# A change to a kernel

A Trainium2 kernel in raw Bass. Each change is traced through the code before it is run; then its result is given, and at the end why.

## The inputs

From the reference program:

~~~python
D_MODEL = 1024
BATCH = 1
SEQ = 256
DEPTH = 1
HEAD_DIM = 64
D_MIX = D_MODEL
GDN_HEADS = (D_MIX // 2) // HEAD_DIM
GDN_WIDTH = GDN_HEADS * HEAD_DIM
SWA_Q_HEADS = (D_MIX - GDN_WIDTH) // HEAD_DIM
SWA_KV_HEADS = 2
SWA_GROUP = SWA_Q_HEADS // SWA_KV_HEADS
SWA_WIDTH = SWA_Q_HEADS * HEAD_DIM
SWA_KV_WIDTH = SWA_KV_HEADS * HEAD_DIM
WINDOW = 128
CONV_WIDTH = 4
CHUNK = 64
D_FF = ((8 * D_MODEL // 3 + 255) // 256) * 256
PROJ_WIDTH = 4 * GDN_WIDTH + 2 * GDN_HEADS + SWA_WIDTH + 2 * SWA_KV_WIDTH
EPS = 1e-6
DEPTH_2 = 2
N_MIXERS = 2
N_HEADS = 16
HEAD_DIM_2 = D_MODEL // N_HEADS
CONV_WIDTH_2 = 3
BRANCHES = ((128, 1), (512, 4), (2048, 16))
NUM_BUCKETS = 32
MAX_DISTANCE = 2048
D_FF_2 = ((8 * D_MODEL // 3 + 255) // 256) * 256
NEG_INF = -1e30
_drawn_inputs = setup_inputs
def setup_inputs(seed=0):
    out = dict(first_inputs(seed))
    for name, value in second_inputs(seed + 1).items():
        if name != "x":
            out[name + "_2"] = value
    return out
def setup_inputs(seed=0):
    import zlib
    import numpy as np
    out = dict(_drawn_inputs(seed))
    spreads = {}
    factors = {'q_norm_w': 3.393, 'k_norm_w': 3.835, 'rel_bias_2': 3.025, 'sinks': 6.881}
    for name, (base, spread) in spreads.items():
        noise = np.random.default_rng([zlib.crc32(name.encode()), seed]).standard_normal(out[name].shape)
        drawn = base * np.exp(spread * noise) if base else spread * noise
        out[name] = __import__('jax').numpy.asarray(drawn.astype(out[name].dtype))
    for name, factor in factors.items():
        out[name] = (out[name] * factor).astype(out[name].dtype)
    return out
~~~

## The kernel

This version passes the check below. Parts that the changes do not touch are left out, as marked.

~~~python
from contextlib import ExitStack
import numpy as np
import concourse.bass as bass
from concourse import mybir
F32, F32R = mybir.dt.float32, mybir.dt.float32r
ALU, ACT, AX = mybir.AluOpType, mybir.ActivationFunctionType, mybir.AxisListType
P = 128
T = 256
TT = T // P
HALF = P // 2
D = 1024
KD = D // P
FF = 2816
JF = FF // 256
HD = 64
EPS = 1e-6
BIG = 1e30
# ... lines 18 to 24 stand in the diff
EARLY_BLOCKS = 1
W_IN, W_OUT = 0, 11
FFN_BASE = [15, 64, 113]
CONV_BASE, CONV_OUT = 48, 60
QKV_BASE, ATT_OUT = 97, 109
N_WEIGHTS = 146
MOD_START = (0, 8, 16, 20, 24)
# ... lines 32 to 38 stand in the diff
STREAM_ORDER += list(zip([r for r in range(N_WEIGHTS + MOD_TOTAL) if r not in {q for q, _, _ in STREAM_ORDER}],
                         ["mod"] * MOD_TOTAL, range(MOD_TOTAL)))
STREAM_ORDER.sort()
GATES_LAST = {6: 8, 7: 9, 8: 10, 9: 6, 10: 7}
ROW_OF = {(kind, n): r for r, kind, n in STREAM_ORDER}
LOADS = [(kind, n, ROW_OF[kind, GATES_LAST.get(n, n) if kind == "w" else n])
         for _, kind, n in STREAM_ORDER if kind == "w" or n >= MOD_START[1]]
LOAD_AT = {(kind, n): i for i, (kind, n, _) in enumerate(LOADS)}
# ... lines 47 to 50 left out
def gate_block(f, j):
    return FFN_BASE[f] + max(3 * j - 1, 0)
def down_block(f, j):
    return FFN_BASE[f] + 3 * j + (4 if j < JF - 1 else 2)
def steps_of_pe():
    at, n = {}, 0
    for w in range(FFN_BASE[0]):
        n += 1
        at[w] = n
    for f, (mixer, count) in enumerate(((CONV_BASE, 16), (QKV_BASE, 16), (N_WEIGHTS, 0))):
        for j in range(JF):
# ... lines 62 to 64 left out
            at[gate_block(f, j)] = at[gate_block(f, j) + 1] = n
# ... lines 66 to 69 left out
        at[down_block(f, JF - 1)] = n
# ... lines 71 to 75 left out
BY_FEATURES = ((0, 0), (0, 1), (1, 0), (1, 1))
BY_TOKENS = ((0, 0), (1, 0), (0, 1), (1, 1))
ROWED = (0, 1, 2, 4)
def slots():
    at = {w: w % 3 for w in range(FFN_BASE[0])}
    for f, mixer in enumerate((CONV_BASE, QKV_BASE, N_WEIGHTS)):
        for j in range(JF):
            at[gate_block(f, j)] = 3 * (j % 2)
            at[gate_block(f, j) + 1] = 3 * (j % 2) + 1
            at[down_block(f, j)] = 2 if j < JF - 1 else 3
# ... lines 86 to 94 left out
    out, at = {}, 0
# ... lines 96 to 105 left out
BIG_INDEX = {n: i for i, (n, _) in enumerate(BIG_LIST)}
BIG_BANKS = [0, 1, 2] * 2 + [0, 1] + [3, 2, 0, 1] * 3 + [3, 2, 0] + [1, 0, 2, 1]
def big_reads(upto, engine):
    return sum(e == engine for _, e in BIG_LIST[:upto + 1])
class Semaphores:
    def __init__(self, new):
# ... lines 112 to 131 left out
        self.mod_ready = new("mod_ready")
        self.dve_step = new("dve_step")
# ... lines 134 to 152 left out
        self.x_ready = new("x_ready")
# ... lines 154 to 157 left out
        self.rstd_ready = new("rstd_ready")
        self.t_ready = new("t_ready")
# ... lines 160 to 209 left out
        self.o_copied = new("o_copied")
# ... lines 211 to 250 left out
def build(nc, stream, x_in, consts_in, vectors_in, gab_in, t5_onehot, t5_log, rel_bias, out):
    t5_scratch = nc.dram_tensor("t5_scratch", (16, 384), F32, kind="Internal")
    with ExitStack() as ctx:
# ... lines 254 to 265 left out
        zero_r = sb("zero_r", [P, 512], F32R)
# ... lines 267 to 272 left out
        a2 = sb("a2", [P, 8])
# ... lines 274 to 294 left out
        with ExitStack() as one:
# ... lines 296 to 303 left out
            inv_b = p1("inv_b", [P, 4 * 4 * P])
# ... lines 305 to 318 left out
            os_ = p1("out_stat", [P, 3, TT * 8])
            rb = p1("rel_bias_sb", [32, 16])
            c_columns = p1("c_columns", [P, 8, 32])
        sc1 = nt[:, 0:6, :].rearrange("p a b -> p (a b)").rearrange("p (h c) -> p h c", h=4)
        eg = pT1[:, :, :].rearrange("p a b -> p (a b)")[:, 0:512].rearrange("p (a b) -> p a b", a=4)
        flat = lambda b: b.rearrange("p a b -> p (a b)")
# ... lines 325 to 331 stand in the diff
        t5r = XT[0:16, 1, 0:384]
        DT = X
        kT, qT, kbT = kqb[:, 0:4, :], kqb[:, 4:8, :], kqb[:, 8:12, :]
        head_sq = [X[:, w, :] for w in range(4)] + [qkT[:, w, :] for w in range(3)]
        vT = inv_p[:, 0:1024].rearrange("p (a b) -> p a b", a=4)
        pad = inv_p[:, 1024:1024 + 2 * 259].rearrange("p (a b) -> p a b", a=2)
        cacc = XT[:, 0, :]
        u0, vn, r1 = inv_b[:, 0:512], inv_b[:, 512:1024], inv_b[:, 1024:1536]
        S1 = inv_b[:, 1536:1792]
# ... lines 341 to 343 left out
        sc_other = inv_b[:, 320:1856].rearrange("p (h c) -> p h c", h=4)
        soft_other = inv_b[:, 1856:1904].rearrange("p (a b) -> p a b", a=6)
# ... lines 346 to 370 left out
        B = [ctx.enter_context(nc.psum_tensor(f"bank{i}", [P, 512], F32)) for i in range(4, 8)]
# ... lines 372 to 425 left out
        def _(sp):
            def load(i):
                if i >= RING:
                    kind, n, _ = LOADS[i - RING]
# ... lines 430 to 460 left out
        def _(pool):
            pool.memset(c_columns[:, :, :], 0.0).then_inc(s.pool_zeroed, 1)
            pool.memset(zero_r[:, :].bitcast(F32), 0.0).then_inc(s.pool_zeroed, 1)
# ... lines 464 to 502 left out
            pool.wait_ge(s.x_ready, 8)
# ... lines 504 to 509 left out
        def _(act):
# ... lines 511 to 521 left out
            def hi(w):
                r = weight_load(w)
                act.wait_ge(raw_landed[r % RING], (r // RING + 1) * 16)
                if FORMER[w] is not None:
                    act.wait_ge(s.block_used, STEP[FORMER[w]])
                act.activation(high_of(w), raw_of(r), ACT.Copy).then_inc(s.hi_ready, 1)
            def squares(n):
                link(act.activation(root_tmp[:, :], ones, ACT.Sqrt))
                for m in range(KD):
                    if n:
                        act.wait_ge(s.x_ready, 8 * (n - 1) + m + 1)
                    elif m % 4 == 0:
                        act.wait_ge(s.x_upper_loaded if m else s.x_lower_loaded, 16)
                    act.activation(nt[:, m, :], x[:, m, :], ACT.Square).then_inc(s.squared, 1)
            def root(n):
                act.wait_ge(s.inv_ready, n + 1)
                act.activation(rms[:, :], inv[:, :], ACT.Sqrt).then_inc(s.rms_ready, 1)
                if n in (2, 4):
                    act.wait_ge(s.rstd_ready, ROWED.index(n) + 1)
                    act.activation(rrow[:, :], B[3][:, 256:512], ACT.Copy).then_inc(s.row_copied, 1)
            def h_high(n, ks=range(KD)):
                for k in ks:
                    act.wait_ge(s.t_ready, 8 * n + k + 1)
# ... lines 545 to 565 left out
            hi(1)
# ... lines 567 to 580 left out
            for w in range(6):
                hi(w + 2)
# ... lines 583 to 608 left out
            hi(8)
# ... lines 610 to 613 left out
            hi(9)
# ... lines 615 to 617 left out
            hi(10)
# ... lines 619 to 630 left out
            hi(11)
# ... lines 632 to 671 left out
            for gi in range(4):
                act.wait_ge(s.xtr_ready, gi + 1)
                act.activation(X[:, gi, :].rearrange("p (i lo hi) -> p i lo hi", lo=4, hi=32),
                               big(f"tr{gi}")[:, :].rearrange("p (i hi lo) -> p i lo hi", lo=4, hi=32), ACT.Copy).then_inc(s.x_copied, 1)
            for l in range(1, NEXP):
# ... lines 677 to 683 left out
                if l == 3:
                    exps(1, sc_other, range(2))
                    hi(12)
# ... lines 687 to 699 left out
            hi(13)
# ... lines 701 to 707 left out
            for par in range(2):
                rows = slice(64 * par, 64 * par + 64)
                act.activation(oT[rows, :, 0:P], B[2 + par][rows, :].rearrange("p (a b) -> p a b", a=4), ACT.Copy).then_inc(s.o_copied, 1)
# ... lines 711 to 713 left out
            for par in range(2):
                rows = slice(64 * par, 64 * par + 64)
                act.activation(oT[rows, :, P:T], B[par][rows, :].rearrange("p (a b) -> p a b", a=4), ACT.Copy).then_inc(s.o_copied, 1)
            act.wait_ge(s.o_copied, 4)
            act.activation(osq, oT, ACT.Square).then_inc(s.o_squared, 1)
            act.wait_ge(s.o_inv, 1)
            act.activation(os_[:, 2, :], os_[:, 1, :], ACT.Sqrt).then_inc(s.o_rms, 1)
            for i in range(2):
                act.wait_ge(s.o_gated, i + 1)
                act.activation(h_hi[:, 2 * i:2 * i + 2, :], oT[:, 2 * i:2 * i + 2, :], ACT.Copy).then_inc(s.o_hi_done, 1)
            hi(14)
            hi(15)
            hi(16)
            def silu(f, j, t):
                act.wait_ge(s.block_used, STEP[f, j, t])
                if f + j:
                    act.wait_ge(s.hid_ready, TT * (JF * f + j - 1) + t + 1)
                act.activation(sg[:, T * t:T * t + T], B[t][:, 0:256], ACT.Silu,
                               scale=rms[:, t:t + 1] if f else 1.0).then_inc(s.silu_ready, 1)
            def hid_high(f, j):
                act.wait_ge(s.ht_ready, JF * f + j + 1)
                act.activation(hid_parts(j)[0].rearrange("p a b -> p (a b)"), B[2][:, :], ACT.Copy).then_inc(s.hid_hi_ready, 1)
# ... lines 736 to 744 left out
            def turn(n):
                link(act.activation(root_tmp[:, :], ones, ACT.Sqrt))
                for k in range(KD):
                    act.wait_ge(s.x_turned, 4 * (n - 2) + k // 2 + 1)
                    act.activation(normed(n)[0][:, k, :], turned(n, k), ACT.Identity, scale=norm_scale[n][:, k:k + 1]).then_inc(s.h_hi_ready, 1)
                    if k == 3:
                        for i in range(3):
                            square_piece(n, i, *BY_FEATURES[i])
                square_piece(n, 3, *BY_FEATURES[3])
                root(n)
            def ffn(f, following):
# ... lines 756 to 758 left out
                    squares(1)
                    root(1)
                    h_high(1)
                for j in range(JF):
                    if j:
# ... lines 764 to 777 stand in the diff
                    silu(f, j, 1)
                    if f != 1 and j in (8, 9):
                        spread(f, j - 8)
                    if j == JF - 1 and following:
                        hi(following + 1)
                    if j:
                        hid_high(f, j)
                if following:
                    hi(following + 2)
            ffn(0, CONV_BASE)
            turn(2)
            for i in range(4):
                w = CONV_BASE + 3 * i
                if i == 0:
                    hi(w + 3)
                hi(w + 4)
                hi(w + 5)
                hi(w + 6)
                act.wait_ge(s.by_ready, i + 1)
                act.activation(o_hi[:, 2 * i:2 * i + 2, :], yb, ACT.Copy).then_inc(s.by_hi, 1)
            hi(FFN_BASE[1])
            hi(FFN_BASE[1] + 1)
# ... lines 800 to 802 left out
            for i in range(5):
                w, a = QKV_BASE + 3 * i, i + 1
                if i == 0:
                    hi(w + 3)
                if i < 4:
                    hi(w + 4)
                if i:
                    exps(a, sc2)
                if i < 4:
                    hi(w + 5)
                    hi(w + 6)
# ... lines 814 to 819 left out
            hi(FFN_BASE[2])
            hi(FFN_BASE[2] + 1)
# ... lines 822 to 834 left out
        def _(dve):
# ... lines 836 to 840 left out
            def lo(w):
                dve.wait_ge(s.hi_ready, w)
                dve.tensor_tensor(low_of(w), raw_of(weight_load(w)), high_of(w), ALU.subtract).then_inc(s.lo_ready, 1)
            def accumulate(m):
                r = mod_load(m)
                part = max(i for i in range(4) if MOD_START[i] <= m)
                k = m - MOD_START[part]
                mod_acc = mod_accs[part]
                dve.wait_ge(raw_landed[r % RING], 16 * (r // RING + 1))
                if k:
                    dve.wait_ge(s.mod_accumulated, m - MOD_START[1])
                if part < 2:
                    new = mod_acc_first if k < FIRST_BLOCKS else mod_acc
                    old = mod_acc_first if k <= FIRST_BLOCKS else mod_acc
                    if k == 0:
                        dve.tensor_scalar(new, raw[:, r % RING, :], c_act[:, 0:1], None, ALU.mult).then_inc(s.mod_accumulated, 1)
                    else:
                        dve.scalar_tensor_tensor(out=new, in0=raw[:, r % RING, :], scalar=c_act[:, k:k + 1],
                                                 in1=old, op0=ALU.mult, op1=ALU.add).then_inc(s.mod_accumulated, 1)
                    return
                lower, upper = raw[:, r % RING, 0:BLOCK // 2], raw[:, r % RING, BLOCK // 2:]
                if k == 0:
                    link(dve.tensor_scalar(mod_acc, lower, c_act[:, 0:1], None, ALU.mult))
                else:
                    link(dve.scalar_tensor_tensor(out=mod_acc, in0=lower, scalar=c_act[:, 2 * k:2 * k + 1],
                                                  in1=mod_acc, op0=ALU.mult, op1=ALU.add))
                dve.scalar_tensor_tensor(out=mod_acc, in0=upper, scalar=c_act[:, 2 * k + 1:2 * k + 2],
                                         in1=mod_acc, op0=ALU.mult, op1=ALU.add).then_inc(s.mod_accumulated, 1)
            def modulation(part):
                dve.wait_ge(s.mod_summed, part)
                m0 = MOD_COLS[part] // P
                n = (16, 16, 8, 8)[part]
                b0 = V_AT["b_ada"][0] + m0
                ins = dve.tensor_tensor(mods[:, m0:m0 + n], mod_bank[part][:, 480:480 + n], vec[:, b0:b0 + n], ALU.add)
                if part % 2 == 0:
                    link(ins)
                    ins = dve.scalar_tensor_tensor(out=a2[:, :], in0=mods[:, 32:40], scalar=1.0, in1=vecs("norm2"),
                                                   op0=ALU.add, op1=ALU.mult)
                ins.then_inc(s.mod_ready, 1)
# ... lines 880 to 889 left out
            def first_scales(half):
                c, at = slice(4 * half, 4 * half + 4), 480 + 8 * half
                dve.wait_ge(s.rows_summed, 2 * half + 1)
                link(dve.tensor_tensor(a1[:, c], STAT[:, at:at + 4], b_scale[:, c], ALU.add))
                dve.tensor_tensor(a1[:, c], a1[:, c], vecs("norm1")[:, c], ALU.mult).then_inc(s.mod_ready, 1)
            def first_shifts(half):
                c, at = slice(4 * half, 4 * half + 4), 484 + 8 * half
                dve.wait_ge(s.rows_summed, 2 * half + 2)
                dve.tensor_tensor(mods[:, c], STAT[:, at:at + 4], vecs("b_ada")[:, c], ALU.add).then_inc(s.mod_ready, 1)
                dve.wait_ge(s.mod_ready, 2 * half + 2)
            def h_parts_2():
                dve.wait_ge(s.rstd_ready, 2)
                rstd = B[3][:, 256:512]
                def scaled(k):
                    dve.scalar_tensor_tensor(out=nt[:, k, :], in0=x[:, k, :], scalar=a2[:, k:k + 1],
                                             in1=rstd, op0=ALU.mult, op1=ALU.mult).then_inc(s.t_ready, 1)
                def low(k):
                    dve.wait_ge(s.h_hi_ready, 8 + k + 1)
                    dve.scalar_tensor_tensor(out=normed(1)[1][:, k, :], in0=nt[:, k, :], scalar=shift2[:, k:k + 1],
                                             in1=normed(1)[0][:, k, :], op0=ALU.add, op1=ALU.subtract).then_inc(s.h_lo_ready, 1)
                for k in range(KD):
                    scaled(k)
                    if k >= 1:
                        low(k - 1)
                low(KD - 1)
            def residual(last):
                for m in range(KD):
                    if m < KD - 2:
                        dve.wait_ge(s.acc_tile_done, m // 2 + 1)
                    else:
                        dve.wait_ge(s.block_used, last + 1)
                    dve.scalar_tensor_tensor(out=x[:, m, :], in0=acc[:, 256 * m:256 * m + 256], scalar=gate1[:, m:m + 1], in1=x[:, m, :],
                                             op0=ALU.mult, op1=ALU.add).then_inc(s.x_ready, 1)
            dve.wait_ge(s.vectors_loaded, 16)
            dve.wait_ge(s.c_act, 2)
            link(dve.tensor_scalar(qk_w[:, :], vecs("qn_w"), HD ** -0.5, None, ALU.mult))
            link(dve.tensor_copy(sink2[:, :, 0], vecs("sinks")))
            link(dve.tensor_copy(sink2[:, :, 1], vecs("sinks")))
            link(dve.tensor_scalar(b_scale[:, :], vecs("b_ada")[:, 8:16], 1.0, None, ALU.add))
            inverse_mean(0)
# ... lines 930 to 948 left out
            lo(1)
# ... lines 950 to 958 left out
            for w in range(6):
# ... lines 960 to 964 left out
                lo(w + 2)
# ... lines 966 to 1020 left out
            lo(8)
            at = MOD_START[1]
            accumulate(at)
# ... lines 1024 to 1027 left out
            lo(9)
# ... lines 1029 to 1038 left out
            accumulate(at)
            at += 1
            lo(10)
            accumulate(at)
# ... lines 1043 to 1061 left out
                wait_big(f"G{gi}")
                big_read(f"G{gi}", dve.tensor_tensor(four(DT[:, gi, :]), four(big(f"G{gi}")[:, :]),
                                                     Gcol.unsqueeze(2).broadcast_to([P, 4, P]), ALU.subtract))
                wait_read(f"G{gi}")
                dve.tensor_tensor(four(DT[:, gi, :]), four(DT[:, gi, :]), future.unsqueeze(1).broadcast_to([P, 4, P]),
                                  ALU.add).then_inc(s.d_shifted, 1)
# ... lines 1068 to 1073 stand in the diff
                big_read(f"kk{gi}", dve.tensor_tensor(AT[:, gi, :], big(f"kk{gi}")[:, :], DT[:, gi, :], ALU.mult))
            dve.wait_ge(s.head_sums, 2)
            link(dve.tensor_scalar(ss[:, 0, :], STAT[:, 96:116], 1.0 / HD, EPS, ALU.mult, ALU.add))
            dve.reciprocal(ss[:, 1, :], ss[:, 0, :]).then_inc(s.head_inv, 1)
            for gi in range(4):
                wait_big(f"qk{gi}")
# ... lines 1080 to 1092 left out
            for _ in range(EARLY_BLOCKS):
                accumulate(at)
                at += 1
            lo(W_OUT)
# ... lines 1097 to 1136 left out
            for l in range(1, NEXP):
# ... lines 1138 to 1155 left out
                if l == 4:
                    softmax_div(0, sc1)
                    lo(W_OUT + 1)
                if l == 5:
                    softmax_inverse(1)
                    softmax_div(1, sc_other)
# ... lines 1162 to 1169 stand in the diff
                dve.tensor_tensor(corner, corner, B[2 + p][0:HALF, :].rearrange("p (q c) -> p q c", c=HALF),
                                  ALU.subtract).then_inc(s.xt_ready, 1)
            accumulate(at)
            at += 1
            pv_low(1, A[0], h_lo[:, 6:8, :], h_hi[:, 6:8, :])
# ... lines 1175 to 1180 stand in the diff
                dve.tensor_tensor(v4(r1, par), v4(vb[:, 1, :], par), B[par][:, 0:256].rearrange("p (i e) -> p i e", e=HD),
                                  ALU.subtract).then_inc(s.r_done, 1)
            for _ in range(OUTPUT_BLOCKS):
                accumulate(at)
                at += 1
            dve.wait_ge(s.o_sums, 1)
# ... lines 1187 to 1192 left out
                dve.wait_ge(s.gates_ready, 1)
                dve.tensor_tensor(o, o, zT[:, 2 * i:2 * i + 2, :], ALU.mult).then_inc(s.o_gated, 1)
            for i in range(2):
                dve.wait_ge(s.o_hi_done, i + 1)
                dve.tensor_tensor(h_lo[:, 2 * i:2 * i + 2, :], oT[:, 2 * i:2 * i + 2, :], h_hi[:, 2 * i:2 * i + 2, :],
                                  ALU.subtract).then_inc(s.o_lo_done, 1)
# ... lines 1199 to 1210 stand in the diff
                    dve.wait_ge(s.acc_tile_done, 3 * r + i + 1)
                else:
                    dve.wait_ge(s.block_used, STEP[last])
                piece = xt[:, t, 512 * c:512 * c + 512]
                bank = acc_of[r][2 * c + t]
                if r == 1:
# ... lines 1217 to 1223 left out
            def turn(n, last):
# ... lines 1225 to 1229 left out
                for i in range(3):
                    add_piece(n - 1, i, *BY_FEATURES[i], last)
                for k in range(4):
                    low(k)
                add_piece(n - 1, 3, *BY_FEATURES[3], last)
# ... lines 1235 to 1240 left out
            def product(f, j, t):
                dve.wait_ge(s.silu_ready, TT * (JF * f + j) + t + 1)
                if f + j:
                    dve.wait_ge(s.ht_ready, JF * f + j)
# ... lines 1245 to 1250 left out
            def hid_low(f, j):
                high, low = hid_parts(j)
                dve.wait_ge(s.hid_hi_ready, JF * f + j + 1)
                dve.tensor_tensor(low.rearrange("p a b -> p (a b)"), B[2][:, :], high.rearrange("p a b -> p (a b)"),
                                  ALU.subtract).then_inc(s.hid_lo_ready, 1)
            def ffn(f, following):
                if f:
# ... lines 1258 to 1263 stand in the diff
                        lo(down_block(f, j - 1))
                    if f == 0 and j in (2, 3, 4, 5):
                        accumulate(MOD_START[3] + j - 2)
                    lo(gate_block(f, j + 1) if j < JF - 1 else down_block(f, j))
                    product(f, j, 0)
                    if j == 1:
                        hid_low(f, 0)
                    if j < JF - 1:
                        lo(gate_block(f, j + 1) + 1)
                    elif following:
                        lo(following)
                    product(f, j, 1)
                    if f == 0 and j == 7:
                        modulation(3)
                    if j:
                        hid_low(f, j)
                if following:
                    lo(following + 1)
# ... lines 1282 to 1284 left out
            for i in range(4):
                w = CONV_BASE + 3 * i
                if i == 0:
                    lo(w + 2)
                    lo(w + 3)
                    dve.wait_ge(s.row_copied, 1)
                    link(dve.tensor_tensor(rrow2[:, :], rrow[:, :], rrow[:, :], ALU.mult))
                lo(w + 4)
                dve.wait_ge(s.block_used, STEP[w + 1])
                link(dve.tensor_tensor(two(c_sb), two(conv_banks[i % 2][1]), both(rrow2[:, :]), ALU.mult))
                lo(w + 5)
# ... lines 1296 to 1311 left out
                lo(w + 6)
                dve.wait_ge(s.by_hi, i + 1)
                dve.tensor_tensor(o_lo[:, 2 * i:2 * i + 2, :], yb, o_hi[:, 2 * i:2 * i + 2, :], ALU.subtract).then_inc(s.by_lo, 1)
            lo(FFN_BASE[1])
            lo(FFN_BASE[1] + 1)
# ... lines 1317 to 1321 left out
            for i in range(5):
# ... lines 1323 to 1325 left out
                if i < 4:
                    if i == 0:
                        lo(w + 2)
                        lo(w + 3)
                        dve.wait_ge(s.row_copied, 2)
                        link(dve.tensor_scalar(back(rrow2[:, :], TT), rrow[:, :].rearrange("p (n c) -> p n c", n=TT), HD ** -0.5, None, ALU.mult))
                    lo(w + 4)
# ... lines 1333 to 1336 left out
                    lo(w + 5)
# ... lines 1338 to 1340 left out
                if i < 4:
                    dve.wait_ge(s.block_used, STEP[w + 1])
                    dve.tensor_tensor(k2[:, i % 2, :, :], two(A[1]), both(rrow[:, :]), ALU.mult).then_inc(s.qk_scaled, 1)
                    lo(w + 6)
                if i:
                    pv_low(a, A[3] if i < 4 else Bs[0], o_lo[:, 2 * i - 2:2 * i, :], o_hi[:, 2 * i - 2:2 * i, :])
            lo(FFN_BASE[2])
            lo(FFN_BASE[2] + 1)
# ... lines 1349 to 1372 left out
        def _(pe):
            def mm(o, l, r, start, stop):
                return pe.matmul(o, l, r, start=start, stop=stop, skip_group_check=True)
            def by_halves(o, l, r, start, stop):
                for par in range(2):
                    half = slice(HALF * par, HALF * par + HALF)
                    ins = mm(o[half, :], l[:, half], r, start, stop)
                return ins
            def three(o, wh, wl, xh, xl, first, last):
                mm(o, wh, xh, first, False)
                mm(o, wh, xl, False, False)
                return mm(o, wl, xh, False, last)
            def column_half(w, bank, ks, after_one=None):
# ... lines 1386 to 1389 left out
                for k in ks:
# ... lines 1391 to 1394 left out
                    elif w == 0 and k == 6:
# ... lines 1396 to 1435 left out
            def token_rows(w, oh_, ol_, k0, banks, order=BY_FEATURES, first=False, r=None, halfway=None, before_last=None):
                pe.wait_ge(s.lo_ready, w + 1)
                for i, (c, t) in enumerate(order):
# ... lines 1439 to 1444 left out
                    for k in range(2):
                        oh, ol = oh_[:, k0 + k, tok], ol_[:, k0 + k, tok]
                        wh, wl = row_pieces((w_hi, w_hi2), w, k, c), row_pieces((w_lo, w_lo2), w, k, c)
                        mm(bank, oh, wh, first and k == 0, False)
                        mm(bank, oh, wl, False, False)
                        ins = mm(bank, ol, wh, False, False)
# ... lines 1451 to 1469 left out
            def rstd(n):
                pe.wait_ge(s.rms_ready, n + 1)
                for t in range(TT):
                    ins = mm(B[3][:, 256 + P * t:256 + P * t + P], rms[:, t:t + 1].broadcast_to([P, P]), ident, True, True)
                ins.then_inc(s.rstd_ready, 1)
            two = lambda b: b[:, :].rearrange("p (a b) -> p a b", a=2)
            def ada(half, i):
# ... lines 1477 to 1479 left out
                for k in range(4):
                    ins = mm(B[i // 2][32 * k:32 * k + 32, :], c_columns[:, 4 * (i % 2) + k, :],
                             ada_raw[i][:, 512 * k:512 * k + 512], i % 2 == 0, i % 2 == 1)
                ins.then_inc(s.ada_used, 1)
            def row_sums(half, u):
                pe.wait_ge(s.rows_copied, 2 * half + u + 1)
                if half + u:
                    pe.wait_ge(s.mod_ready, 2 * half + u)
                for j in range(4):
                    at = 480 + 8 * half + 4 * u + j
                    ins = mm(STAT[:, at:at + 1], mod_rows[half][u][:, P * j:P * j + P], ones, True, True)
                ins.then_inc(s.rows_summed, 1)
            def warm(n):
                for _ in range(n):
                    mm(A[3], zero_r[:, 0:P], zero_r[:, :], True, True)
# ... lines 1495 to 1515 left out
            def modulation(part, columns=range(16)):
                pe.wait_ge(s.mod_accumulated, MOD_START[part + 1] - MOD_START[1])
                for j in columns:
                    ins = by_halves(mod_bank[part][:, 480 + j:481 + j], mod_accs[part][:, P * j:P * j + P], ones, True, True)
                if columns[-1] == (15, 15, 7, 7)[part]:
                    ins.then_inc(s.mod_summed, 1)
# ... lines 1522 to 1527 left out
            def wait_bank(w):
# ... lines 1529 to 1531 left out
                elif v >= 6:
# ... lines 1533 to 1539 left out
            for w in range(6):
                project(w)
                if w == 0:
# ... lines 1543 to 1548 left out
                    mm(B[1][0:16, 0:384], rb[:, :], oh, True, True).then_inc(s.t5_psum, 1)
# ... lines 1550 to 1554 left out
                if w == 4:
                    pe.wait_ge(s.masks_loaded, 16)
                    pe.wait_ge(s.gate_done, 1)
                    for t in range(TT):
                        mm(STAT[:, 32 + 8 * t:40 + 8 * t], tri, g[:, 8 * t:8 * t + 8], True, True)
                    mm(STAT[:, 48:56], ones.broadcast_to([P, P]), g[:, 0:8], True, True).then_inc(s.cum_ready, 1)
# ... lines 1561 to 1574 left out
            def rows(name, coef, tiles, rhs=ident, tts=range(TT), width=T):
                before(name)
                for i, tile in enumerate(tiles):
                    for n, t in enumerate(tts):
                        for par in range(2):
                            col = coef(2 * tile + par, t)
                            ins = mm(big(name)[64 * par:64 * par + 64, width * i + P * n:width * i + P * n + P],
# ... lines 1582 to 1588 left out
            def decay(gi):
                before(f"G{gi}")
                for i in range(4):
                    col = 8 * (gi // 2) + 2 * i + gi % 2
                    ins = mm(big(f"G{gi}")[:, P * i:P * i + P], g[:, col:col + 1].broadcast_to([P, P]), tri, True, True)
                filled(f"G{gi}", ins)
            def products(kind, m, t):
                for gi in (2 * t, 2 * t + 1):
                    before(f"{kind}{gi}")
                for i in range(4):
                    for par in range(2):
                        gi, r = 2 * t + par, slice(64 * par, 64 * par + 64)
                        ins = mm(big(f"{kind}{gi}")[:, P * i:P * i + P], kT[r, i, P * t:P * t + P], m[r, i, P * t:P * t + P], True, True)
# ... lines 1602 to 1657 left out
            def scores(a, bank, q, k):
                for b in range(2):
                    for hh in (2 * b, 2 * b + 1):
                        if a == 1:
                            pe.wait_ge(s.scores_biased, hh + 1)
                        elif a > 0:
                            pe.wait_ge(s.ptrans_copied, 4 * a - 4 + hh + 1)
                    for own in (True, False):
                        for hh in (2 * b, 2 * b + 1):
                            r = slice(64 * (hh % 2), 64 * (hh % 2) + 64)
                            if own:
                                mm(bank[hh][:, 0:256], q(b)[r, P:T], k(b)[r, 0:T], True, True)
                            else:
                                mm(bank[hh][:, 256:384], q(b)[r, 0:P], k(b)[r, 0:P], True, True).then_inc(s.scores_ready, 1)
            def transposes(a, bank, sc, perm):
                for hh in range(4):
# ... lines 1674 to 1678 left out
                    elif a == 1 and hh == 0:
# ... lines 1680 to 1683 left out
            def values(a, bank, pT, v, out=None):
# ... lines 1685 to 1687 left out
                elif a == 2:
                    pe.wait_ge(s.v_scaled, TT)
                for hh in range(4):
                    pe.wait_ge(s.ptrans_copied, 4 * a + hh + 1)
                    o = out[64 * (hh % 2):64 * (hh % 2) + 64, 256 * (hh // 2):256 * (hh // 2) + 256]
                    mm(o[:, 0:P], v(0, hh), pT[:, hh, 256:384], True, True)
                    mm(o[:, P:T], v(0, hh), pT[:, hh, 0:P], True, False)
                    ins = mm(o[:, P:T], v(1, hh), pT[:, hh, P:2 * P], False, True)
# ... lines 1696 to 1703 left out
            def chosen_rows(p):
                for par in range(2):
                    src = XT[:, 2 * p:2 * p + 2, :].rearrange("p g (i two c) -> p (g i) two c", two=2, c=P)[:, :, par, :]
                    ins = mm(B[2 + p][HALF * par:HALF * par + HALF, :].rearrange("p (q c) -> p q c", c=P),
                             second_ident[:, :], src, True, True)
                ins.then_inc(s.xc_ready, 1)
            def compact(l, p):
# ... lines 1711 to 1713 left out
                for q in range(4):
                    for par in range(2):
                        i = 2 * (q % 2) + par
                        ins = mm(B[2 + p][HALF * par:HALF * par + HALF, P * q:P * q + P],
                                 halves(X_of[l][:, 2 * p + q // 2, P * i:P * i + P], l)[1], ident, True, True)
                ins.then_inc(s.xc_ready, 1)
            def below(l, p):
                pe.wait_ge(s.below_ready, 2 * (l - 1) + p + 1)
                for q in range(4):
                    for par in range(2):
                        gi, i = 2 * p + q // 2, 2 * (q % 2) + par
                        at = HALF * (4 * (q // 2) + i)
                        ins = mm(B[p][HALF * par:HALF * par + HALF, HALF * q:HALF * q + HALF],
                                 below_cols[:, p, at:at + HALF], halves(X_of[l][:, gi, P * i:P * i + P], l)[0], True, True)
                ins.then_inc(s.p_ready, 1)
            def change(l, p):
                pe.wait_ge(s.xc_copied, 2 * (l - 1) + p + 1)
                pe.wait_ge(s.p_copied, 2 * (l - 1) + p + 1)
                for q in range(4):
                    for par in range(2):
                        r = slice(HALF * par, HALF * par + HALF)
                        o = B[2 + p][:, HALF * q:HALF * q + HALF] if par else B[p][:, 256 + HALF * q:256 + HALF * q + HALF]
                        ins = mm(o, XC[r, p, P * q:P * q + P], Pm[r, p, HALF * q:HALF * q + HALF], True, True)
                ins.then_inc(s.qt_ready, 1)
            def last_below(p):
                pe.wait_ge(s.x_updated, 4 * (NEXP - 2) + 2 * p + 2)
                pe.wait_ge(s.x_moved, 2 * MOVES.index(NEXP - 1) + p + 1)
                for q in range(8):
                    gi, i = 2 * p + q // 4, q % 4
                    ins = mm(B[p][HALF:P, HALF * q:HALF * q + HALF], AT[0:HALF, gi, P * i + HALF:P * i + P],
# ... lines 1744 to 1749 left out
            def last_change(p):
                pe.wait_ge(s.xf_copied, 3 + p)
                for q in range(8):
                    gi, i = 2 * p + q // 4, q % 4
                    ins = mm(B[2 + p][0:HALF, HALF * q:HALF * q + HALF], Pm6[p][:, HALF * q:HALF * q + HALF],
# ... lines 1755 to 1758 left out
            for l in range(1, NEXP):
                for p in range(2):
                    if l > 1:
                        compact(l, p)
                    elif p:
# ... lines 1764 to 1796 left out
            row_block(W_OUT, h_hi, h_lo, 4, first=True, tiles=range(0, 3))
            pe.wait_ge(s.u_copied, 1)
            for h in range(8):
                r = slice(64 * (h % 2), 64 * (h % 2) + 64)
                e = slice(HD * h, HD * h + HD)
                ins = mm(B[1][r, HD * (h // 2):HD * (h // 2) + HD], kd[:, e], u0[:, e], True, True)
            ins.then_inc(s.s_ready, 1)
            pe.wait_ge(s.xt_ready, 4 + 2)
            for h in range(8):
                r = slice(64 * (h % 2), 64 * (h % 2) + 64)
                ins = mm(B[2 + h % 2][r, P * (h // 2):P * (h // 2) + P], u0[:, HD * h:HD * h + HD], qk_of(h, 0), True, True)
            ins.then_inc(s.o0_ready, 1)
            pe.wait_ge(s.s_copied, 1)
            for i in range(4):
                for par in range(2):
                    r = slice(64 * par, 64 * par + 64)
                    ins = mm(B[par][:, HD * i:HD * i + HD], kbgT[r, i, :], S1[r, HD * i:HD * i + HD], True, True)
            ins.then_inc(s.r_ready, 1)
            row_block(W_OUT, h_hi, h_lo, 4, first=True, tiles=range(3, 6))
# ... lines 1816 to 1820 left out
            row_block(W_OUT, h_hi, h_lo, 4, first=True, tiles=range(6, 8))
            pe.wait_ge(s.vn_copied, 1)
            for h in range(8):
                r = slice(64 * (h % 2), 64 * (h % 2) + 64)
                i = h // 2
                mm(B[h % 2][r, P * i:P * i + P], vn[:, HD * h:HD * h + HD], qk_of(h, 1), h < 2, False)
            for h in range(8):
                r = slice(64 * (h % 2), 64 * (h % 2) + 64)
                i = h // 2
                ins = mm(B[h % 2][r, P * i:P * i + P], S1[r, HD * i:HD * i + HD], qdT[r, i, :], False, True)
            ins.then_inc(s.o1_ready, 1)
            row_block(W_OUT + 1, h_hi, h_lo, 6, tiles=range(0, 4))
# ... lines 1833 to 1837 left out
            row_block(W_OUT + 1, h_hi, h_lo, 6, tiles=range(4, 6))
            pe.wait_ge(s.o_rms, 1)
            for j in range(2):
                for i in range(2):
                    for par in range(2):
                        for t in range(TT):
                            h = 2 * (2 * j + i) + par
                            ins = mm(B[j][64 * par:64 * par + 64, T * i + P * t:T * i + P * t + P],
# ... lines 1846 to 1857 stand in the diff
                wh, wl = pair_of((w_hi, w_hi2), w), pair_of((w_lo, w_lo2), w)
                high, low = normed(n)
                if t == 0:
                    pe.wait_ge(s.lo_ready, w + 2)
                if f + j:
                    pe.wait_ge(s.hid_ready, TT * (JF * f + j - 1) + t + 1)
                tok, bank = slice(P * t, P * t + P), two(B[t])
                for k in range(KD):
# ... lines 1866 to 1869 left out
                    mm(bank, high[:, k, tok], wh[:, k, :, :], k == 0, False)
                    mm(bank, high[:, k, tok], wl[:, k, :, :], False, False)
                    ins = mm(bank, low[:, k, tok], wh[:, k, :, :], False, k == KD - 1)
                ins.then_inc(s.block_used, 1)
            def turn_hid(f, j):
                pe.wait_ge(s.hid_ready, TT * (JF * f + j) + TT)
                if f + j:
                    pe.wait_ge(s.hid_lo_ready, JF * f + j)
                for i in range(2):
                    for t in range(TT):
# ... lines 1880 to 1885 stand in the diff
                    ins.then_inc(s.xt_psum, 1)
            def spread(f, half):
                if f == 0:
                    pe.wait_ge(s.mod_ready, 7)
                if half:
                    pe.wait_ge(s.bc_copied, f + 1)
                v = gate2 if f == 0 else vecs("final")
                for i in range(4):
                    at = 4 * half + i
                    ins = mm(B[3][:, P * i:P * i + P], v[:, at:at + 1].broadcast_to([P, P]), ident, True, True)
                ins.then_inc(s.bc_ready, 1)
# ... lines 1897 to 1908 stand in the diff
                    if j == 1:
                        turn_hid(f, 0)
                    if f == 0 and j == 7:
                        modulation(3, range(8))
                    if f != 1 and j in (8, 9):
                        spread(f, j - 8)
# ... lines 1915 to 1917 left out
                    pe.wait_ge(s.hid_lo_ready, JF * f + j)
                    token_rows(down_block(f, j - 1), *hid_parts(j - 1), 0, A, first=j == 1, halfway=lambda: turn_hid(f, j))
                pe.wait_ge(s.hid_lo_ready, JF * f + JF)
                token_rows(down_block(f, JF - 1), *hid_parts(JF - 1), 0, A, order=BY_FEATURES if f < 2 else BY_TOKENS, r=2 * f + 1,
# ... lines 1922 to 2004 left out
def lay_out(v):
# ... lines 2006 to 2018 left out
    def swiglu(wg, wu, wd):
        out = []
        for j in range(JF + 1):
            if j < JF:
# ... lines 2023 to 2036 left out
    for _, kind, n in STREAM_ORDER:
# ... lines 2038 to 2041 left out
        k, at = n - MOD_START[part], MOD_COLS[part]
# ... lines 2043 to 2083 left out
~~~

## The check

Each version is built for the chip and then run in the instruction-level simulator with its race detector on. The run must end, and the outputs must be finite and agree with the reference within bounds. A version can fail by a data race, a semaphore race, a deadlock, NaN or inf, wrong values, a read of memory that it has not written, or a refusal by the build. The simulator fills memory that was never written with NaN and refuses most reads of bytes that still belong to an earlier tile.

## Change 1, to the kernel above

~~~diff
--- before.py
+++ after.py
@@ -18,7 +18,7 @@
 BLOCK = 2048
 RING = 3
 OUTPUT_BLOCKS = 4
-WARM_NORM1 = 6
+WARM_NORM1 = 4
 H_SHIFT, H_ROOM = (32, 0, 32, 0, 32, 0), 96
 NEXP = 6
 MOVES = (2, 4, 5)
@@ -32,7 +32,7 @@
 MOD_COLS = (0, 2048, 4096, 5120)
 MOD_TOTAL = MOD_START[-1]
 LOOP_W = 14
-MOD_AT = ((0, 8), (9, 1), (10, 1), (W_OUT, 1 + EARLY_BLOCKS), (W_OUT + 2, 3), (LOOP_W, 6 - EARLY_BLOCKS)) + tuple((FFN_BASE[0] + 3 * j + 2, 1) for j in (2, 3, 4, 5))
+MOD_AT = ((0, 8), (9, 1), (10, 1), (W_OUT, 2 + EARLY_BLOCKS), (W_OUT + 2, 2), (LOOP_W, 6 - EARLY_BLOCKS)) + tuple((FFN_BASE[0] + 3 * j + 2, 1) for j in (2, 3, 4, 5))
 def raw_index(w):
     return w + sum(n for at, n in MOD_AT if at <= w)
 STREAM_ORDER = [(raw_index(w), "w", w) for w in range(N_WEIGHTS)]
@@ -325,7 +325,7 @@
         mod_rows = [[inv_b[:, 1024 * i + 512 * u:1024 * i + 512 * u + 512] for u in range(2)] for i in range(2)]
         ada_raw = [flat(AT), flat(qkT), flat(X), flat(kqb[:, 0:8, :])]
         mod_accs = [None, flat(kqb[:, 0:8, :]), flat(kqb[:, 8:12, :]), None]
-        mod_acc_first, FIRST_BLOCKS = inv_b[:, :], 3
+        mod_acc_first, FIRST_BLOCKS = inv_b[:, :], 4
         gabT, swa_vT = pT1[0:16, 3, 0:T], pT1[:, 3, 0:T]
         oh = XT[0:32, 2, 0:384]
         t5l = XT[0:16, 3, 0:384]
@@ -764,14 +764,16 @@
                         hi(down_block(f, j - 1))
                     hi(gate_block(f, j + 1) if j < JF - 1 else down_block(f, j))
                     if f + j == 0:
+                        hi(gate_block(0, 1) + 1)
+                    silu(f, j, 0)
+                    if j == 1:
+                        hid_high(f, 0)
+                    if f + j == 0:
                         act.wait_ge(s.h_lo_ready, 8 * 2)
                         for i, (c, t) in enumerate(BY_FEATURES):
                             act.wait_ge(s.xt_psum, i + 1)
                             act.activation(xt[:, t, 512 * c:512 * c + 512], A[2 * c + t], ACT.Copy).then_inc(s.xt_copied, 1)
-                    silu(f, j, 0)
-                    if j == 1:
-                        hid_high(f, 0)
-                    if j < JF - 1:
+                    elif j < JF - 1:
                         hi(gate_block(f, j + 1) + 1)
                     elif following:
                         hi(following)
@@ -1068,6 +1070,8 @@
             for gi in range(3):
                 decay(gi)
             decay(3)
+            accumulate(at)
+            at += 1
             for gi in range(4):
                 wait_big(f"kk{gi}")
                 dve.wait_ge(s.d_normed, gi + 1)
@@ -1162,8 +1166,6 @@
                     accumulate(at)
                     at += 1
                     pv_low(0, A[0], h_lo[:, 4:6, :], h_hi[:, 4:6, :])
-            accumulate(at)
-            at += 1
             for p in range(2):
                 dve.wait_ge(s.qt_ready, 2 * (NEXP - 1) + p + 1)
                 corner = X[0:HALF, 2 * p:2 * p + 2, :].rearrange("p g (i c) -> p (g i) c", c=P)[:, :, HALF:P]
@@ -1175,6 +1177,8 @@
             lo(W_OUT + 2)
             dve.wait_ge(s.s_ready, 1)
             dve.tensor_copy(S1, B[1][:, 0:256]).then_inc(s.s_copied, 1)
+            accumulate(at)
+            at += 1
             dve.wait_ge(s.r_ready, 1)
             v4 = lambda ap, par: ap.rearrange("p (i two e) -> p i two e", two=2, e=HD)[:, :, par, :]
             for par in range(2):
@@ -1199,12 +1203,11 @@
             while at < MOD_START[3]:
                 accumulate(at)
                 at += 1
+            modulation(1)
             lo(14)
-            modulation(1)
-            modulation(2)
             lo(15)
+            lo(16)
             residual(14)
-            lo(16)
             both = lambda row: row.unsqueeze(1).broadcast_to([P, 2, T])
             def add_piece(r, i, c, t, last):
                 if i < 3:
@@ -1258,6 +1261,7 @@
                     dve.wait_ge(s.rms_ready, 2 * f + 2)
                 else:
                     inverse_mean(1)
+                    modulation(2)
                     h_parts_2()
                 for j in range(JF):
                     if j:
@@ -1846,12 +1850,10 @@
                                      os_[:, 2, 8 * t + h:8 * t + h + 1].broadcast_to([P, HD]), ident, True, True)
                 ins.then_inc(s.o_rows, 1)
             row_block(W_OUT + 1, h_hi, h_lo, 6, tiles=range(6, 8))
+            modulation(1)
             pe.wait_ge(s.o_lo_done, 1)
             row_block(W_OUT + 2, h_hi, h_lo, 0)
-            pe.wait_ge(s.o_copied, 2)
-            modulation(1)
             pe.wait_ge(s.o_lo_done, 2)
-            modulation(2, range(8))
             row_block(W_OUT + 3, h_hi, h_lo, 2, n=1)
             def gate_up(f, j, t, after_two=None):
                 w, n = gate_block(f, j), 2 * f + 1
@@ -1880,6 +1882,7 @@
                         ins = pe.transpose(B[2][:, T * i + P * t:T * i + P * t + P], hid[:, T * t + P * i:T * t + P * i + P], ident)
                 ins.then_inc(s.ht_ready, 1)
             def x_by_tokens():
+                pe.wait_ge(s.x_ready, 8)
                 for c, t in BY_FEATURES:
                     for i in range(4):
                         ins = pe.transpose(A[2 * c + t][:, P * i:P * i + P], x[:, 4 * c + i, P * t:P * t + P], ident)
@@ -1897,12 +1900,12 @@
             def ffn(f):
                 if f == 0:
                     sums(1, 2)
+                    modulation(2, range(8))
+                    x_by_tokens()
                     rstd(1)
                     for _ in range(WARM_NORM1):
                         mm(B[0][:, :], zero_r[:, 0:P], zero_r[:, :], True, True)
                 gate_up(f, 0, 0, (lambda: turn(2 * f + 1, 1)) if f else None)
-                if f == 0:
-                    x_by_tokens()
                 gate_up(f, 0, 1)
                 for j in range(1, JF):
                     gate_up(f, j, 0)
~~~

### Trace

1. The diff, hunk by hunk.
- WARM_NORM1 goes from 6 to 4: two fewer dummy matmuls into B[0].
- MOD_AT: the W_OUT group grows from 2 to 3 blocks and the W_OUT+2 group shrinks from 3 to 2. Stream rows and ring order change.
- FIRST_BLOCKS goes from 3 to 4: k=3 now lands in `inv_b`, and k=4 crosses to kqb.
- ACT ffn, f+j==0: `hi(gate_block(0,1)+1)` and `silu(0,0,0)` now precede the four xt copies out of A.
- DVE: one accumulate is added after decay, one is removed before the corner loop, and one is added after the S1 copy.
- DVE: `modulation(1)` moves before lo(14), lo(16) before residual, and `modulation(2)` to ffn(0) between `inverse_mean(1)` and `h_parts_2()`.
- PE: `modulation(1)` moves before the o_lo_done 1 wait, and the o_copied 2 wait goes. `modulation(2, range(8))` moves after sums(1,2). x_by_tokens gains an x_ready 8 wait and moves before rstd(1).

2. Block counts. MOD_AT sums to 8+1+1+3+2+5+4 = 24, which equals MOD_TOTAL. Ring order around the change is w8, k0, w9, k1, w10, k2, k3, k4, w11, w12, k5, k6, w13, k7, 16..19, w14. DVE order is lo(8), k0, lo(9), k1, lo(10), k2, k3 (new), k4 (EARLY_BLOCKS), lo(11), lo(12) at l==4, k5 in the loop, k6 after the corner, lo(13), k7 (new), then OUTPUT_BLOCKS 16..19. The `while` then runs zero trips. Orders agree, taking the partly printed loop as one accumulate, as the old total of 12 requires.

3. Can the ring of 3 deadlock? w11 needs k2's slot, w12 needs k3's, w13 needs w12's and w14 needs m=17's. k2 follows lo(10) directly, and hi(12) runs at l==3, after k3 and k4. hi(14) comes after o_hi_done, when DVE has passed 19. No cycle appears.

4. FIRST_BLOCKS=4. k=3 reads and writes `inv_b`. k=4 reads `inv_b` and writes kqb[:,0:8] at the EARLY_BLOCKS place, where k=3 did so before, after the qk reads. The last read of `inv_b` stays at the same program point. Each k waits on `mod_accumulated` for its predecessor. Apart from PE's in its `modulation`, waits by other engines on that count, if any, are left out.

5. Removed `pe.wait_ge(s.o_copied, 2)`. It guarded banks that ACT copies into oT. PE still runs `pe.wait_ge(s.o_rms, 1)` earlier. The o_rms increment follows o_squared on ACT, which follows `act.wait_ge(s.o_copied, 4)`. All four copies are therefore complete before `modulation(1)` writes, so the removed wait was implied. The definition of `mod_bank` is left out, so whether its bank meets DVE's reads of the o_rows banks cannot be settled.

6. gate1 on DVE. `modulation(1)` writes mods[16:32] and residual reads gate1 as a pointer scalar. Formerly the `link` inside `modulation(2)` stood between. Is there a wait now? residual waits acc_tile_done or block_used. Those come from row blocks of weight 14, which consume lo(14), and lo(14) is issued after `modulation(1)`. A DVE completion later in queue order is thus observed before the gate1 read. The row block's wait line is not printed, but its operand is lo(14)'s result. This closes.

7. ACT and PE around x_by_tokens. PE waits x_ready 8, so every read of acc in A by residual is done before the transposes write A. ACT's copies wait xt_psum 1..4, and PE increments these before gate_up. `silu(0,0,0)` waits block_used, and PE reaches that gate_up after h_hi and h_lo. h_high(1) runs before the loop, so nothing there depends on the copies. `hi(gate_block(0,1)+1)` needs slot 4 and its raw load only. The xt copies still wait h_lo_ready 16, which DVE raises without xt. No cycle is seen. The warm matmuls write B[0] with start True and gate_up overwrites it at k == 0, so two fewer change no value.

8. `modulation(2)` on DVE. Its last two instructions are `link(ins)` on mods[32:40], then `ins = dve.scalar_tensor_tensor(out=a2[:, :], ...)` with `ins.then_inc(s.mod_ready, 1)`. The link orders mods before a2. Nothing in the function waits for a2 itself. mod_ready reaches 6 at its completion.

9. What follows directly is `h_parts_2()`. It runs `dve.wait_ge(s.rstd_ready, 2)`, then scaled(0), which reads `scalar=a2[:, k:k + 1]`. Does rstd_ready 2 imply that a2 was written? rstd(1) on PE waits `s.rms_ready` 2. ACT's root(1) raises that after `inv_ready` 2. `inverse_mean(1)` raises inv_ready, and it stands before `modulation(2)` in DVE order. PE's other steps before rstd(1) are sums(1,2), modulation(2) (waiting mod_accumulated 12) and x_by_tokens (waiting x_ready 8). None waits on mod_ready 6 or on a later DVE increment.

10. Could the engine's own order cover this? The Trainium skill's VectorE page says the DRAIN does not make a same-engine read-after-write safe: a [P,1] statistic used as the next op's per-partition scalar operand was read stale with no semaphore between. That is the form here: the a2 write, a wait on an unrelated chain, then an a2 column as scalar. The kernel guards such pairs elsewhere. `first_shifts` ends in `dve.wait_ge(s.mod_ready, 2 * half + 2)`, and `link` follows each small constant.

11. Did the old order close it? There `modulation(2)` preceded lo(15), residual, `inverse_mean(1)` and rstd(1). The rstd chain began with inverse_mean, after a2 in DVE order, so rstd_ready 2 implied a2. The move puts a2's write behind the increment that carried this order. Values would probably be right in simulated time, but no semaphore orders the pair.

12. PE `modulation(2)` beside sums(1,2). DVE's `inverse_mean(1)` reads the sums while PE may write mod_bank[2], and rstd(1) writes B[3][:,256:512] before DVE is known to have read mod_bank[2]. If either bank coincides there is a further conflict. The bank lines are left out, so this is not relied on.

13. Weighing. Ring order, counts, o_copied, gate1 and the A banks close. The a2 write and its read by scaled(0) are unordered on every schedule, since the only wait between them follows from work issued before the write. The forecast is a report by the race detector of a data race on `a2`, with no deadlock and finite values otherwise.

Verdict before the run: it fails with a data race (chance of passing: 14 in 100).

### Result

The version failed with a data race.

~~~text
RaceCondition: Single-core race (core 0)
READ(a2) without proper synchronization with prior op WRITE(a2) which is DVE instruction #267, but this READ is only synchronized with DVE instructions through #266.
Prior Instruction I-2278 : DVE TensorScalarPtr wait:S[dve_step]>=93 out=[dt.float32@a2_set:[[8, 128], [1, 8]]] in=[dt.float32@mods_set+32:[[48, 128], [1, 8]], 1, dt.float32@vec_set+16:[[211, 128], [1, 8]]] op0=AluOpType.add reverse0=False op1=AluOpType.mult reverse1=False apply_transpose=False is_tensor_scalar_addr=False is_scalar_tensor_tensor=True is_tensor_tensor_scan=False negate_second_output=False  update:S[mod_ready]++1
Current Instruction I-2280 : DVE TensorScalarPtr wait:S[rstd_ready]>=2 out=[dt.float32@norm_tmp_set:[[2048, 128], [1, 256]]] in=[dt.float32@x_res_set:[[2048, 128], [1, 256]], dt.float32@a2_set:[[8, 128], [1, 1]], dt.float32@bank7_set+256:[[512, 128], [1, 256]]] op0=AluOpType.mult reverse0=False op1=AluOpType.mult reverse1=False apply_transpose=False is_tensor_scalar_addr=False is_scalar_tensor_tensor=True is_tensor_tensor_scan=False negate_second_output=False  update:S[t_ready]++1
~~~

## Trying a fix

Steps 8, 9 and 11 found it: DVE #267, I-2278, writes `a2` and raises `mod_ready` to 6; I-2280 holds only `rstd_ready` 2, covering DVE through #266. A PE wait for 6 before `rstd(1)` restores that chain, and keeps later PE writes behind the bank read of step 12.

~~~diff
--- before.py
+++ after.py
@@ -1903,4 +1903,5 @@
                     modulation(2, range(8))
                     x_by_tokens()
+                    pe.wait_ge(s.mod_ready, 6)
                     rstd(1)
                     for _ in range(WARM_NORM1):
~~~

`rstd_ready` 2 now follows `mod_ready` 6, so `scaled(0)` is ordered after the `a2` write. The count is four from the first scales and shifts, then one each from `modulation(1)` and `modulation(2)`. No cycle: DVE's `modulation(2)` needs only the sums and columns that PE issues earlier. The `mod_bank` lines are left out, and a later fault around the `xt` copies may still show, but the earlier steps ran without a report. Chance of passing: 85 in 100.

The patched version passed the check.

The run confirms that no race on `a2` remains and no other fault shows; the patched version was not run on a chip. The wait cures the fault but adds more order than the pair needs: `rstd(1)` and its warm matmuls no longer overlap DVE's `modulation(2)`. A DVE wait for `mod_ready` 6 before `scaled(0)` would spare that. It would leave step 12's bank read unordered against `rstd(1)`, and whether that matters rests on left-out lines. One clause of the try is false: `rstd_ready` 2 covers DVE only up to `inverse_mean(1)`. #266, the `mods` write of `modulation(2)`, is covered by the wait of I-2278 for `dve_step` 93.

## Why change 1 failed

The deciding rule is the message's: the check wants a same-engine read-after-write on VectorE ordered by a semaphore wait or an explicit drain. The Trainium skill's VectorE page agrees that the engine's DRAIN does not make such a pair safe. For the waiting engine's own compute, a wait on another engine's result that followed a compute instruction's signal proves only the work issued up to that instruction.

Before the change, `modulation(2)` stood ahead of residual and `inverse_mean(1)`, so the signal that starts the `rstd(1)` chain carried the `a2` write with it.

The page measured stale pointer scalars between consecutive operations. Here a wait through PE work lies between, so whether a chip reads stale values is unclear.

The trace in hindsight. The forecast was right. Steps 8 to 11 decided it.

Step 2 overreaches in "as the old total of 12 requires". The old code had `while at < MOD_START[3]`, which absorbs any remainder, so the total of 12 does not fix the trips in the partly printed loop.

Steps 2, 5, 7 and 12 rest partly on left-out lines: the loop, `mod_bank`, the A banks and the sums. Of step 12's two doubts, PE's `modulation(2)` beside the read of the sums stands unchanged in the patched version, which passed. The other, `rstd(1)` against the read of `mod_bank[2]`, is now ordered by the added wait, so the pass does not settle whether those banks coincide. No run reported a fault in `gate1`.

To carry over. When a compute write is moved later on its own engine, list the semaphores that implied it for its readers and check that each reader still waits on at least one whose chain starts at the write's own increment or at that of a later compute instruction or drain of the engine, or, for a reader on the same engine, that an explicit drain stands between.
